# A change to a kernel

A Trainium2 kernel in raw Bass. Each change is traced through the code before it is run; then its result is given, and at the end why.

## The inputs

From the reference program:

~~~python
D_MODEL = 1024
BATCH = 1
SEQ = 256
DEPTH = 2
GRID_W = 64
CTX_LEN = 256
QBLK = 128
EPS = 1e-6
NEG_INF = -1e30
ROPE_DIM = 64
ROPE_BASE = 10000.0
N_MOD = 9
FFN_DIM = 2816
FFN_RES = 0.5
N_BRANCH = 3
DIFF_D = 64
DIFF_HEADS = D_MODEL // (2 * DIFF_D)
DIFF_V = 2 * DIFF_D
WIN_HEAD_DIM = 64
WIN_Q_HEADS = D_MODEL // WIN_HEAD_DIM
WIN_KV_HEADS = WIN_Q_HEADS // 4
WIN_GROUP = WIN_Q_HEADS // WIN_KV_HEADS
WINDOW = 128
WIN_SCALE = WIN_HEAD_DIM ** -0.5
MLA_HEADS = D_MODEL // 128
MLA_Q_RANK = 384
MLA_KV_RANK = 256
MLA_NOPE = 128
MLA_ROPE = ROPE_DIM
MLA_V = 128
MLA_SCALE = (MLA_NOPE + MLA_ROPE) ** -0.5
MIX_SPLITS = (
    DIFF_HEADS * 2 * DIFF_D,
    DIFF_HEADS * 2 * DIFF_D,
    DIFF_HEADS * DIFF_V,
    WIN_Q_HEADS * WIN_HEAD_DIM,
    WIN_KV_HEADS * WIN_HEAD_DIM,
    WIN_KV_HEADS * WIN_HEAD_DIM,
    MLA_Q_RANK,
    MLA_KV_RANK,
    MLA_ROPE,
    N_BRANCH * D_MODEL,
)
MIX_IN = sum(MIX_SPLITS)
_drawn_inputs = setup_inputs
def setup_inputs(seed: int = 0) -> dict:
    key = jax.random.key(seed)
    ks = jax.random.split(key, 19)
    nrm = lambda k, shape, scale: scale * jax.random.normal(k, shape, jnp.float32)
    return {
        'x': nrm(ks[0], (BATCH, SEQ, D_MODEL), 1.0),
        'c': nrm(ks[1], (BATCH, D_MODEL), 1.0),
        'ctx': nrm(ks[2], (BATCH, CTX_LEN, D_MODEL), 1.0),
        'c_ctx': nrm(ks[3], (D_MODEL,), 1.0),
        'ada_w': nrm(ks[4], (DEPTH, D_MODEL, N_MOD * D_MODEL), 0.3 * D_MODEL ** -0.5),
        'ada_b': nrm(ks[5], (DEPTH, N_MOD * D_MODEL), 0.02),
        'norm_g': 1.0 + nrm(ks[6], (DEPTH, 6, D_MODEL), 0.02),
        'ffn_w_in': nrm(ks[7], (DEPTH, 2, D_MODEL, 2 * FFN_DIM), D_MODEL ** -0.5),
        'ffn_w_out': nrm(ks[8], (DEPTH, 2, FFN_DIM, D_MODEL), FFN_DIM ** -0.5),
        'mix_w_in': nrm(ks[9], (DEPTH, D_MODEL, MIX_IN), D_MODEL ** -0.5),
        'diff_lambda': nrm(ks[10], (DEPTH, 4, DIFF_D), 0.1),
        'diff_subln_g': 1.0 + nrm(ks[11], (DEPTH, DIFF_V), 0.02),
        'win_sink': nrm(ks[12], (DEPTH, WIN_Q_HEADS), 0.5),
        'mla_q_norm_g': 1.0 + nrm(ks[13], (DEPTH, MLA_Q_RANK), 0.02),
        'mla_kv_norm_g': 1.0 + nrm(ks[14], (DEPTH, MLA_KV_RANK), 0.02),
        'mla_w_uq': nrm(ks[15], (DEPTH, MLA_Q_RANK, MLA_HEADS * (MLA_NOPE + MLA_ROPE)), MLA_Q_RANK ** -0.5),
        'mla_w_ukv': nrm(ks[16], (DEPTH, MLA_KV_RANK, MLA_HEADS * (MLA_NOPE + MLA_V)), MLA_KV_RANK ** -0.5),
        'branch_w': nrm(ks[17], (DEPTH, N_BRANCH, D_MODEL, D_MODEL), D_MODEL ** -0.5),
        'mix_w_out': nrm(ks[18], (DEPTH, D_MODEL, D_MODEL), D_MODEL ** -0.5),
    }
def setup_inputs(seed=0):
    import zlib
    import numpy as np
    out = dict(_drawn_inputs(seed))
    spreads = {}
    factors = {'norm_g': 5.389,
     'diff_lambda': 5.383,
     'diff_subln_g': 8.0,
     'win_sink': 8.0,
     'mla_q_norm_g': 8.0,
     'mla_kv_norm_g': 8.0}
    for name, (base, spread) in spreads.items():
        noise = np.random.default_rng([zlib.crc32(name.encode()), seed]).standard_normal(out[name].shape)
        drawn = base * np.exp(spread * noise) if base else spread * noise
        out[name] = jnp.asarray(drawn.astype(out[name].dtype))
    for name, factor in factors.items():
        out[name] = (out[name] * factor).astype(out[name].dtype)
    return out
~~~

## The kernel

This version passes the check below. Parts that the changes do not touch are left out, as marked.

~~~python
import itertools
from contextlib import ExitStack
import numpy as np
import concourse.bass as bass
from concourse import mybir
F32 = mybir.dt.float32
F32R = mybir.dt.float32r
ALU = mybir.AluOpType
ACT = mybir.ActivationFunctionType
AX_X = mybir.AxisListType.X
P = 128
D = 1024
KC = D // P
S = 256
T = 512
LAYERS = 2
FFN = 2816
FC = FFN // P
N_MOD = 9
GRID_W = 64
# ... lines 21 to 25 left out
QC, KVC = Q_RANK // P, KV_RANK // P
# ... lines 27 to 29 left out
SILU = "silu_and_others"
EXP_TANH = "exp_and_others"
RAW = 4
SPLIT = 2
BANKS = 2
SCORE, TURN, OUT = 2, 6, 7
TOKEN_BANKS = {("v_b", 0): [2, 3], ("v_a", 0): [4, 5, 2, 3], ("v_b", 1): [4, 5], ("v_a", 1): [2, 3, 4, 5],
               ("uv", 0): [2, 3, 4, 5, 6, 7, 4, 5]}
STAT, ADA_BANK = 6, 7
HALF_STAT = 7
HEAD = 8
BATCHES = 2
# ... lines 42 to 48 stand in the diff
        self.c, self.step, self.i = c, step, i
    def plus(self, k):
        return Idx(self.c + k, self.step, self.i)
    def val(self, extra=0):
        if isinstance(self.i, int):
# ... lines 54 to 65 left out
def wait(eng, sem, value):
    if isinstance(value, int) and value <= 0:
        return
    eng.wait_ge(sem, value)
# ... lines 70 to 76 left out
class Phase:
    def __init__(self, kind, layer, src=None, tokens=None, first=0, iters=0, groups=0, tiles=0, adds=None,
                 sub=None, post=None, pre=None, vectors=(), per_tile=1, dst=None, cols=0, x=None,
                 kpg=0, mode=None, blocks=0, nq=0, r=0, inside=(), scale=1.0, side=(), after=None, span=None,
                 head=False, fresh=False, products=(), half=False):
        self.kind, self.layer, self.src, self.tokens, self.first = kind, layer, src, tokens, first
        self.iters, self.groups, self.tiles, self.adds = iters, groups, tiles, dict(adds or {})
        self.sub, self.post, self.pre, self.vectors = sub, post, pre, vectors
        self.per_tile, self.dst, self.cols, self.x, self.kpg = per_tile, dst, cols, x, kpg
        self.mode, self.blocks, self.nq, self.r, self.inside = mode, blocks, nq, r, inside
        self.scale, self.side, self.after = scale, side, after
        self.span = slice(*(span or (0, tokens)))
        self.head, self.fresh, self.products, self.halved = head, fresh, products, half
# ... lines 90 to 112 left out
def make_plan():
# ... lines 114 to 131 left out
        first_half.products = (add("y", layer, span=(S, T), **kw),)
# ... lines 133 to 139 left out
    for layer in range(LAYERS):
        last = layer == LAYERS - 1
        nq = S if last else T
        def ffn(sub, tokens, post, pre, head=None):
            made = vectors[(layer, sub)]
            first = 0
            if head:
                products = add("head", layer, src="ffn_in", sub=sub, tokens=S, iters=1, groups=HEAD, tiles=HEAD,
# ... lines 148 to 164 left out
        for half in range(2):
            products = (
# ... lines 167 to 215 left out
    for ph in plan:
        ph.g, ph.n, ph.half, ph.at, ph.heads = g, n, pairs, dict(at), heads
# ... lines 218 to 246 left out
    for ph in plan:
# ... lines 248 to 250 left out
    for ph in plan:
        ph.overlapped = id(ph) in insiders
    products = [ph for ph in plan if ph.iters]
    products[0].peel_first = True
    next(ph for ph in products if ph.kind == "rope").peel_first = True
    products[-1].peel_last = True
    return plan, g
def build(nc, io, silu_rows, x_kept, out):
    plan, all_groups = make_plan()
    lambda_init = [0.8 - 0.6 * float(np.exp(-0.3 * l)) for l in range(LAYERS)]
    with ExitStack() as ctx:
        def sb(name, shape, dt=F32):
            return ctx.enter_context(nc.sbuf_tensor(name, shape, dt))
# ... lines 264 to 269 left out
        cos = sb("cos", [P, S])
        sin = sb("sin", [P, S])
        ident = sb("ident", [P, P])
        mask = sb("mask", [P, 2, P])
# ... lines 274 to 279 left out
        mods = sb("mods", [P, LAYERS, N_MOD, KC, 2])
        ada_b = sb("ada_b", [P, LAYERS, N_MOD, KC, 2])
        norm_g = sb("norm_g", [P, LAYERS, 6, KC, 2])
        cvec = sb("cvec", [P, KC, 2])
        subg = sb("subg", [P, LAYERS])
        lat_g = sb("lat_g", [P, LAYERS, QC + KVC])
        dlam = sb("dlam", [64, LAYERS, 4])
# ... lines 287 to 290 left out
        sink = sb("sink", [P, LAYERS, 16])
# ... lines 292 to 302 left out
        def at(name, shape, offset, dt=F32):
            assert offset + int(np.prod(shape[1:])) * 4 <= arena_bytes, name
            return nc.alloc_sbuf_tensor_at(name, shape, dt, offset=arena_at + offset)
        KB = 1024
        shift_w = at("shift_w", [P, KC, D], 0)
        scale_w = at("scale_w", [P, KC, D], 32 * KB)
# ... lines 309 to 323 left out
        v_a = at("v_a", [P, 4, D], 32 * KB)
# ... lines 325 to 330 left out
        v_c = at("v_c", [P, 4, D], 56 * KB)
# ... lines 332 to 349 left out
        ident_r = at("ident_r", [P, P], 110 * KB, F32R)
        mask_r = at("mask_r", [P, 2, P], 110 * KB + 512, F32R)
        ps = ctx.enter_context(nc.psum_tensor("ps", [P, 8, 512], F32))
        def sem(name):
# ... lines 354 to 363 stand in the diff
        silu_rows_made = sem("silu_rows_made")
        silu_rows_stored = sem("silu_rows_stored")
        c_all_loaded = sem("c_all_loaded")
        c_spread = sem("c_spread")
        hi_ready = sem("hi_ready")
        lo_ready = sem("lo_ready")
        group_used = sem("group_used")
        bank_free = [sem(f"bank_free{b}") for b in range(HEAD)]
        first_shift = sem("first_shift")
        shifts_made = sem("shifts_made")
        ada_dot = sem("ada_dot")
        done = {name: sem(f"{name}_done") for name in (
# ... lines 376 to 379 left out
        rope_mul = sem("rope_mul")
        x_stored = sem("x_stored")
        x_back = sem("x_back")
        mask_rounded = sem("mask_rounded")
        tanh_made = sem("tanh_made")
        first_done = sem("first_done")
        acc_zero = sem("acc_zero")
        lam_sum = sem("lam_sum")
        lam_exp = sem("lam_exp")
        dve_step = sem("dve_step")
        stored = sem("stored")
        block = ctx.enter_context(nc.Block())
# ... lines 392 to 481 left out
        c_all = work[:, 0:4, :].rearrange("p c n -> p (c n)")
        products = work[:, 4:8, :].rearrange("p (s c) n -> p s (c n)", s=2)
# ... lines 484 to 513 left out
        def of_c(t, ph, b):
            pair, half = divmod(b, ph.nq // S)
# ... lines 516 to 526 left out
        def act_attention(act, ph):
# ... lines 528 to 539 left out
            def turned_copy(u, n):
# ... lines 541 to 543 left out
                act.activation(turned(ph, u, n)[:, 0:nk], ps[:, TURN, 0:nk], ACT.Copy).then_inc(done["pt"], 1)
# ... lines 545 to 599 left out
        def dve_attention(dve, ph, step):
# ... lines 601 to 616 left out
            def normalize(u):
# ... lines 618 to 621 left out
                if ph.mode == "a":
# ... lines 623 to 625 left out
                    dve.scalar_tensor_tensor(p0, p1, cf[:, e:e + 1], p0, ALU.mult, ALU.add).then_inc(done["prob"], 1)
# ... lines 627 to 631 left out
                dve.tensor_scalar(p1, p1, rc[:, e, 1:2], None, ALU.mult).then_inc(done["prob"], 1)
            def squares(b):
                dve.wait_ge(done["yraw"], base(ph, "yraw") + b + 1)
                for t in range(rows):
                    part = yraw[:, b % 2, t * P:(t + 1) * P]
                    step(dve.scalar_tensor_tensor(ya[:, b, 0:P], part, 1.0, part, ALU.mult, ALU.mult,
                                                  accum_out=ysum[:, b, t:t + 1]))
                sums, inverses = ysum[:, b, 0:rows], rch[:, b, 0:rows, 0]
                step(dve.tensor_tensor(sums, sums, inverses, ALU.mult))
                dve.tensor_tensor(sums, sums, inverses, ALU.mult).then_inc(done["ysq"], 1)
# ... lines 642 to 676 left out
        def pe_attention(pe, ph):
# ... lines 678 to 739 left out
            def turn_output(b):
# ... lines 741 to 743 left out
                for t in range(ph.nq // P):
                    cs = slice(t * P, (t + 1) * P)
                    last = pe.transpose(ps[:, TURN, cs], yraw[:, b % 2, cs], ident[:, :])
# ... lines 747 to 766 left out
        def pool_attention(pool, ph):
            nq = ph.nq
            yield
            for s in range(ph.steps):
                for b in ended(ph, s - 4):
# ... lines 772 to 774 left out
                    factors = yfac[:, b % 2, 0:rows].unsqueeze(2).to_broadcast([P, rows, P])
                    pool.tensor_tensor(part, part, factors, ALU.mult).then_inc(done["yscaled"], 1)
# ... lines 777 to 782 left out
        @block.sync
        def _(sp):
            sp.dma_start(cvec[:, :, :], io["cvec"]).then_inc(c_loaded, 16)
            sp.dma_start(c_all[:, :], io["c_rows"].to_broadcast([P, 2 * D])).then_inc(c_all_loaded, 16)
# ... lines 787 to 811 stand in the diff
                    g = Idx(ph.g + j, ph.groups, i)
                    wait(sp, lo_ready, g.val(1 - RAW))
                    src, n = source(ph, i, j)
                    sp.dma_start(raw[:, g.ring(RAW), 0:n], src).then_inc(raw_loaded[g.ring(RAW)], 16)
            for ph in plan:
# ... lines 817 to 819 left out
                elif ph.iters:
                    run(sp, ph, lambda i, ph=ph: group_loads(ph, i))
            for b in range(BATCHES):
                some = slice(b * KC // BATCHES, (b + 1) * KC // BATCHES)
                sp.wait_ge(done["x"], base(plan[-1], "x") + b + 1)
                sp.dma_start(out[:, some, :], x[:, some, 0:S]).then_inc(stored, 16)
            sp.wait_ge(stored, 16 * BATCHES)
        @block.gpsimd
        def _(pool):
# ... lines 829 to 836 left out
            def spill(ph):
                pool.wait_ge(done["x"], residual(ph, KC - 1))
                many = S if ph.layer == LAYERS - 1 else T
                pool.dma_start(x_kept[:, :, 0:many], x[:, :, 0:many]).then_inc(x_stored, 16)
            def load_ada(block):
                index = block.val()
                src = io["ada_rows"][index] if isinstance(index, int) else \
                    io["ada_rows"][bass.ds(index, 1)].rearrange("o p n -> (o p) n")
                slot = block.ring(ADA_RING)
                pool.dma_start(ada[:, slot, :], src).then_inc(ada_loaded[slot], 16)
            def spread_c(ph, first):
                pool.wait_ge(done["xlo"], base(ph, "xlo"))
                pool.wait_ge(silu_rows_stored, 16)
                pool.dma_start(c_all[:, :], silu_rows.to_broadcast([P, 2 * D])).then_inc(c_spread, 16)
# ... lines 851 to 853 left out
            def feed_modulation_vectors(ph):
                first = ada_order.index(ph.vectors[0]) * KC
                spread_c(ph, first)
                def body(i):
                    for j in range(ADA_RING):
                        block = Idx(first + j, ADA_RING, i)
                        pool.wait_ge(ada_dot, Idx(2 * (first + j + 1), 2 * ADA_RING, i).val())
                        load_ada(block.plus(ADA_RING))
                with pool.Fori(0, len(ph.vectors) * KC // ADA_RING - 1) as i:
                    body(i)
            def cosine(ph, i, j):
# ... lines 865 to 868 left out
                pool.tensor_tensor(acc[:, r.ring(2) * S:(r.ring(2) + 1) * S],
                                   tmp[:, r.ring(2), 0:S], cos[:, :], ALU.mult).then_inc(rope_mul, 1)
            def pool_tiles(region):
                for ph in region.inside:
                    if ph.kind == "latnorm":
                        for tick in range(ticks_of(ph)):
                            yield
                    else:
                        for j in range(ph.tiles):
                            yield
# ... lines 879 to 885 stand in the diff
            for ph in plan:
                if ph.kind == "ffn_in" and ph.vectors:
                    feed_modulation_vectors(ph)
                if ph.kind == "norm" and ph.halved:
                    for part in ph.products:
# ... lines 891 to 905 left out
                        for j in range(ph.tiles):
                            add_square(Idx(base(ph, "sq") + j, ph.tiles, i), j % 2, ph.span)
                    run(pool, ph, body)
                if ph.kind == "attn" and ph.mode == "a":
# ... lines 910 to 916 stand in the diff
                            block = side_block(ph, i * ph.tiles + j) if ph.side else None
                            if block is not None and side_start(ph) <= block < side_start(ph) + KC - ADA_RING:
                                pool.wait_ge(ada_dot, 2 * (block + 1))
                                load_ada(Idx(block + ADA_RING, 0, 0))
# ... lines 921 to 927 left out
        @block.scalar
        def _(act):
# ... lines 930 to 941 left out
            def inverse(bank, cols, width, stat, name="stat"):
# ... lines 943 to 945 left out
                act.activation(dst, ps[:, bank, cols], ACT.Ln, bias=eps[:, 0:1], scale=1.0 / width)\
# ... lines 947 to 959 left out
            def act_tile(ph, i, j):
# ... lines 961 to 979 left out
                elif ph.dst == "lat":
                    c = ph.first + j
                    if c == 0:
                        act.wait_ge(done["made"], base(ph, "made"))
                        act.activation(ident_r[:, :], ident[:, :], ACT.Copy)
                        act.activation(mask_r[:, :, :], mask[:, :, :], ACT.Copy).then_inc(mask_rounded, 1)
# ... lines 986 to 1052 left out
            def token_tiles(ph, i):
                dst = {"v_a": v_a, "v_b": v_b, "uv": v_c}[ph.src]
                act.wait_ge(group_used, last_group(ph, i, 0).val(1))
                for t in token_blocks(ph):
                    act.activation(dst[:, t, i * ph.cols:(i + 1) * ph.cols],
                                   ps[:, token_bank(ph, i, t), 0:ph.cols], ACT.Copy).then_inc(done["vk"], 1)
# ... lines 1059 to 1073 left out
            def normed_high(ph, c):
                l, sub = ph.pre
                act.wait_ge(done["scaled"], base(ph, "scaled") + c + 1)
                for s in streams(ph.span):
                    last = act.activation(xhi[:, c, sl(s)], work[:, c, sl(s)], ACT.Identity,
                                          bias=mods[:, l, 3 * sub, c, s:s + 1])
                last.then_inc(done["xhi"], 1)
            def act_norm(ph):
                inverse(HALF_STAT, ph.span, D, base(ph, "stat") + 1)
# ... lines 1083 to 1088 left out
                inverse(HALF_STAT, ph.span, D, base(ph, "stat") + 2)
                yield
                yield
                for c in range(0, KC, 2):
                    normed_high(ph, c)
                    normed_high(ph, c + 1)
                    yield
            use_table(SILU)
# ... lines 1097 to 1103 stand in the diff
                tk = ph.tokens
                if ph.kind == "norm" and ph.halved:
                    beside(act_norm(ph), itertools.chain(*[act_products(part) for part in ph.products]))
                elif ph.overlapped:
                    pass
                elif ph.kind == "norm":
                    if ph.post:
                        inverse(STAT, ph.span, D, base(ph, "stat") + 1)
                    if ph.pre:
                        for c in range(KC):
                            if ph.post:
                                act.wait_ge(done["x"], residual(ph, c))
                            elif c == 0:
                                act.wait_ge(x_loaded, 16)
                            if c < 2:
                                wait(act, done["acc"], base(ph, "acc"))
                            else:
                                act.wait_ge(done["xsum"], base(ph, "xsum") + c - 1)
                            act.activation(tmp[:, c % 2, 0:tk], x[:, c, 0:tk], ACT.Square)\
                               .then_inc(done["xsq"], 1)
# ... lines 1124 to 1131 stand in the diff
                    def body(i, ph=ph, tk=tk):
                        for j in range(2):
                            g = Idx(ph.g + 2 * j, ph.groups, i)
                            split_hi(g.plus(1))
# ... lines 1136 to 1138 left out
                            act.activation(tmp[:, 0, 0:tk], ps[:, a.ring(BANKS), 0:tk], ACT.Silu)\
# ... lines 1140 to 1148 left out
                elif ph.kind == "y":
                    use_table(LN_EXP)
                    if ph is lambda_beside:
                        act.wait_ge(lam_sum, 1)
                        act.activation(elam[:, :, :], ps[:, STAT, 0:2 * LAYERS].rearrange("p (l n) -> p l n", n=2),
# ... lines 1154 to 1194 left out
        def _(dve):
# ... lines 1196 to 1202 left out
            def step(ins):
                nonlocal steps
                ins.then_inc(dve_step, 1)
                steps += 1
                dve.wait_ge(dve_step, steps)
            def low(ph, c):
                tk = ph.tokens
                dve.wait_ge(done["mhi"], base(ph, "mhi") + c + 1)
                dve.scalar_tensor_tensor(mlo[:, c, 0:tk], merged[:, c, 0:tk], 0.5, mhi[:, c, 0:tk].bitcast(F32),
                                         ALU.mult, ALU.subtract).then_inc(done["mlo"], 1)
            def dve_tile(ph, i, j):
# ... lines 1214 to 1233 left out
                elif ph.kind == "ymerge":
# ... lines 1235 to 1241 left out
                    dve.scalar_tensor_tensor(dst, sig[:, j, 0:tk], 1.0, out, ALU.add, ALU.mult).then_inc(free, 1)
# ... lines 1243 to 1246 left out
            def dve_latnorm(ph):
                for t, (first, tk, width) in enumerate([(0, ph.tokens, Q_RANK), (QC, T, KV_RANK)]):
                    n = bank(ph, 0, t)
                    dve.wait_ge(done["lln"], base(ph, "lln") + t + 1)
                    dve.tensor_scalar(lsq[:, first, 0:tk], ps[:, n.ring(BANKS), 0:tk], -0.5 / width, -0.5 * EPS,
                                      ALU.mult, ALU.add).then_inc(bank_free[n.ring(BANKS)], 1)
                    yield
            def latents_scaled(ph):
# ... lines 1255 to 1260 left out
                def scaled(c, tk, dst):
                    dve.scalar_tensor_tensor(lat[:, c, 0:tk], lat[:, c, 0:tk], lat_g[:, ph.layer, c:c + 1], dst,
                                             ALU.mult, ALU.mult).then_inc(done["lt"], 1)
# ... lines 1264 to 1299 left out
            def dve_tiles(region):
                for ph in region.inside:
                    if ph.kind == "latnorm":
                        yield from dve_latnorm(ph)
                    else:
                        side = latents_scaled(ph.after) if ph.after else None
                        for j in range(ph.tiles):
                            for half in dve_tile(ph, 0, j):
# ... lines 1308 to 1341 stand in the diff
                                          dlam[:, l, 2 * n + 1:2 * n + 2], ALU.mult).then_inc(consts_made, 1)
                for l in range(LAYERS):
                    step(dve.tensor_scalar(subg[:, l:l + 1], subg[:, l:l + 1], 1.0 - lambda_init[l], None, ALU.mult))
                step(dve.tensor_scalar(nsink[:, :, :], sink[:, :, :], -1.0, None, ALU.mult))
            def residual_ready(ph):
                l, sub = ph.post
# ... lines 1348 to 1350 left out
            def gated(ph, c):
                dve.tensor_tensor(work[:, c, ph.span], work[:, c, ph.span], inv[:, ph.span], ALU.mult)\
# ... lines 1353 to 1357 left out
            def scaled(ph, c):
                l, sub = ph.pre
                for s in streams(ph.span):
                    last = dve.scalar_tensor_tensor(work[:, c, sl(s)], x[:, c, sl(s)],
                                                    mods[:, l, 3 * sub + 1, c, s:s + 1], inv[:, sl(s)],
                                                    ALU.mult, ALU.mult)
                last.then_inc(done["scaled"], 1)
            def normed_low(ph, c):
                l, sub = ph.pre
                dve.wait_ge(done["xhi"], base(ph, "xhi") + c + 1)
                for s in streams(ph.span):
                    last = dve.scalar_tensor_tensor(xlo[:, c, sl(s)], work[:, c, sl(s)],
                                                    mods[:, l, 3 * sub, c, s:s + 1],
                                                    xhi[:, c, sl(s)].bitcast(F32), ALU.add, ALU.subtract)
                last.then_inc(done["xlo"], 1)
            def residual_added(ph, b):
                many = [P, KC // BATCHES, S]
                dve.tensor_tensor(batch(work, ph, b), batch(work, ph, b),
                                  inv[:, ph.span].unsqueeze(1).to_broadcast(many), ALU.mult).then_inc(done["gated"], 1)
# ... lines 1377 to 1413 left out
            def ada_block(block):
                slot = block.ring(ADA_RING)
                dve.wait_ge(c_spread, 16 * spreads)
                dve.wait_ge(ada_loaded[slot], block.lap(ADA_RING, 1) * 16)
                for s in range(2):
# ... lines 1419 to 1422 left out
                    dve.scalar_tensor_tensor(products[:, s, :], ada[:, slot, :], 1.0, c_all[:, s * D:(s + 1) * D],
                                             ALU.mult, ALU.mult, accum_out=to).then_inc(ada_dot, 1)
# ... lines 1425 to 1433 left out
            def finish_vectors(ph):
# ... lines 1435 to 1437 left out
                span = slice(2 * (FIRST_ADA * KC + first), 2 * (FIRST_ADA * KC + last))
# ... lines 1439 to 1445 left out
            for ph in plan:
                tk = ph.tokens
                if ph.kind == "norm" and ph.halved:
                    beside(dve_norm(ph), itertools.chain(*[dve_products(part) for part in ph.products]))
                elif ph.overlapped:
                    pass
                elif ph.kind == "norm":
                    if ph.post:
                        newton(step, dve, base(ph, "inv") + 1, STAT, ph.span, D)
# ... lines 1455 to 1460 left out
                        for c in range(KC):
                            if c + 1 < KC:
                                gated(ph, c + 1)
                            added(ph, c)
# ... lines 1465 to 1479 stand in the diff
                elif ph.kind == "ffn_in":
                    def body(i, count, first, ph=ph, tk=tk):
                        for j in range(2):
                            g = Idx(ph.g + 2 * j, ph.groups, i)
# ... lines 1484 to 1489 left out
                            dve.tensor_tensor(tmp[:, 1, 0:tk], tmp[:, 0, 0:tk], ps[:, b.ring(BANKS), 0:tk],
                                              ALU.mult).then_inc(bank_free[b.ring(BANKS)], 1)
# ... lines 1492 to 1503 left out
                    start, block = 0, ada_order.index(ph.vectors[0]) * KC
                    while start < ph.iters:
# ... lines 1506 to 1509 left out
                        if end - start > 1:
                            with dve.Fori(start, end) as i:
                                body(i, count, block - start * count)
                        else:
                            body(start, count, block - start * count)
                        block += (end - start) * count
                        start = end
                    finish_vectors(ph)
                elif ph.kind == "y":
# ... lines 1519 to 1522 left out
                    if ph is lambda_beside:
                        dve.wait_ge(lam_exp, 1)
                        for l in range(LAYERS):
                            step(dve.scalar_tensor_tensor(lam[:, l:l + 1], elam[:, l, 1:2], lambda_init[l],
                                                          elam[:, l, 0:1], ALU.subtract, ALU.subtract))
                elif ph.kind in ("rope", "plain") and not ph.overlapped:
                    if 0 in ph.side:
                        spreads += 1
                    for i in range(ph.iters):
                        for j in range(ph.tiles):
                            for half in dve_tile(ph, i, j):
                                pass
                            block = side_block(ph, i * ph.tiles + j + 1) if ph.side else None
                            if block is not None:
                                ada_block(Idx(block, 0, 0))
# ... lines 1538 to 1560 left out
        @block.tensor
        def _(pe):
            def shift_products(blocks):
                pe.wait_ge(silu_c, 1)
                for block in blocks:
                    if block % ADA_PAIR == 0:
                        pe.wait_ge(shift_w_loaded[block // ADA_PAIR], 16)
                    for c in range(KC):
                        last = pe.matmul(ps[:, ADA_BANK, 2 * block:2 * block + 2],
                                         shift_w[:, block, c * P:(c + 1) * P], cvec[:, c, :],
                                         start=c == 0, stop=c == KC - 1)
                last.then_inc(first_shift, 1)
            def stat(ph, before):
                wait(pe, done["refined"], base(ph, "inv") + before)
                wait(pe, done["pt"], base(ph, "pt"))
                pe.matmul(ps[:, STAT, 0:ph.tokens], ones[:, :], acc[:, 0:ph.tokens], start=True, stop=True)\
                  .then_inc(done["stat"], 1)
            def group_pieces(ph, j):
                if ph.src == "ffn_out":
                    tile, part = divmod(j, 3)
# ... lines 1581 to 1649 left out
            def token_products(ph, i, j):
# ... lines 1651 to 1655 left out
                for low in range(2):
# ... lines 1657 to 1659 left out
                    for t in blocks:
# ... lines 1661 to 1663 left out
                        for c in range(ph.kpg):
# ... lines 1665 to 1667 left out
                            cols = slice(c * ph.cols, (c + 1) * ph.cols)
                            tokens = slice(t * P, (t + 1) * P)
# ... lines 1670 to 1682 left out
            def pe_norm(ph):
                def total(parts):
                    for part in parts:
                        last = pe.matmul(ps[:, HALF_STAT, ph.span], ones[:, :], part, start=part is parts[0],
# ... lines 1687 to 1702 left out
            for ph in plan:
                if ph.kind == "norm" and ph.halved:
                    beside(pe_norm(ph), itertools.chain(*[pe_products(part) for part in ph.products]))
                elif ph.overlapped:
                    pass
                elif ph.kind == "norm":
# ... lines 1709 to 1716 stand in the diff
                            pe.wait_ge(done["xsq"], base(ph, "xsq") + c + 1)
# ... lines 1718 to 1724 stand in the diff
                elif ph.kind == "v":
                    wait(pe, done["exp"], base(ph, "exp"))
                    wait(pe, done["pt"], base(ph, "pt"))
                    wait(pe, done["yback"], base(ph, "yback"))
# ... lines 1729 to 1733 left out
                elif ph.iters and not ph.overlapped:
                    if ph is lambda_beside:
                        pe.wait_ge(consts_made, 2 + 2 * LAYERS)
                        pe.wait_ge(done["refined"], 1)
                        pe.matmul(ps[:, STAT, 0:2 * LAYERS], ones[0:64, :],
# ... lines 1739 to 1749 left out
def blocked(w):
    *lead, k, m = w.shape
    n = len(lead)
    w = w.reshape(*lead, k // P, P, m // P, P)
    w = w.transpose(*range(n), n + 2, n + 1, n, n + 3)
    return w.reshape(*lead, m // P, P, k)
def by_rows(w, cols, kpg):
    l, k, m = w.shape
    w = w.reshape(l, k // P // kpg, kpg, P, m // cols, cols)
    return w.transpose(0, 4, 1, 3, 2, 5).reshape(l, -1, P, kpg * cols)
def layout(x, c, ctx, c_ctx, ada_w, ada_b, norm_g, ffn_w_in, ffn_w_out, mix_w_in, diff_lambda, diff_subln_g,
           win_sink, mla_q_norm_g, mla_kv_norm_g, mla_w_uq, mla_w_ukv, branch_w, mix_w_out):
    L = LAYERS
    a = {}
# ... lines 1764 to 1774 stand in the diff
    ab = blocked(ffn_w_in).reshape(L, 2, 2, FC, P, D).transpose(0, 1, 3, 2, 4, 5)
    a["ffn_in"] = ab.reshape(L, 2, 2 * FC, P, D)
    a["ffn_out"] = blocked(ffn_w_out)
    cuts = np.cumsum([D, D, D, D, 256, 256, Q_RANK, KV_RANK, ROPE])
    aq, ak, av, bq, bk, bv, cq, ckv, ckr, gates = np.split(mix_w_in, cuts, axis=-1)
    a["qk_a"] = np.concatenate([blocked(aq), blocked(ak)], 1)
    a["v_a"] = by_rows(av, 512, 2)
    bq = bq.reshape(L, D, 2, 2, 4, 64).transpose(0, 1, 2, 4, 3, 5).reshape(L, D, D)
    a["qk_b"] = np.concatenate([blocked(bq), blocked(bk)], 1)
    a["v_b"] = by_rows(bv, 256, 4)
    a["c_lat"] = np.concatenate([blocked(cq), blocked(ckv), blocked(np.concatenate([ckr, ckr], -1))], 1)
    uq = mla_w_uq.reshape(L, Q_RANK, 8, 192)
    uq = np.concatenate([uq[..., :128].reshape(L, Q_RANK, D), uq[..., 128:].reshape(L, Q_RANK, 512)], -1)
    a["uq"] = blocked(uq).reshape(L, 6, 2, P, Q_RANK).transpose(0, 1, 3, 2, 4).reshape(L, 6, P, 2 * Q_RANK)
    ukv = mla_w_ukv.reshape(L, KV_RANK, 8, 256)
    uk = blocked(ukv[..., :128].reshape(L, KV_RANK, D))
    a["uk"] = uk.reshape(L, 4, 2, P, KV_RANK).transpose(0, 1, 3, 2, 4).reshape(L, 4, P, 2 * KV_RANK)
    a["uv"] = by_rows(ukv[..., 128:].reshape(L, KV_RANK, D), 512, 2)
    bw = branch_w.reshape(L, 3, D, D)
    win = bw[:, 1].reshape(L, 2, 2, 4, 64, D).transpose(0, 1, 3, 2, 4, 5).reshape(L, D, D)
    bw = np.stack([bw[:, 0], win, bw[:, 2]], 1)
    gates = gates.reshape(L, D, 3, D).transpose(0, 2, 1, 3)
    a["merge"] = np.stack([blocked(gates), blocked(bw)], 3).reshape(L, 3, 2 * KC, P, D)
    a["wo"] = blocked(mix_w_out)
    a["subg"] = diff_subln_g.T
    lat_g = np.concatenate([mla_q_norm_g, mla_kv_norm_g], -1)
    a["lat_g"] = lat_g.reshape(L, QC + KVC, P).transpose(2, 0, 1)
    a["dlam"] = diff_lambda.transpose(2, 0, 1)
    a["sink"] = win_sink.reshape(L, 2, 2, 4).transpose(0, 1, 3, 2).reshape(1, L * 16)
    token = np.arange(S)
    quarter = ROPE // 4
    freq = (1.0 / (np.float32(10000.0) ** (np.arange(quarter, dtype=np.float32) / np.float32(quarter))))
    freq = freq.astype(np.float32)
    row, col = (token // GRID_W).astype(np.float32), (token % GRID_W).astype(np.float32)
    angles = np.concatenate([freq[:, None] * row] * 2 + [freq[:, None] * col] * 2, 0).astype(np.float32)
    sign = np.where(np.arange(ROPE) // quarter % 2 == 0, -1.0, 1.0)[:, None].astype(np.float32)
    a["cos"] = np.concatenate([np.cos(angles)] * 2, 0).astype(np.float32)
    a["sin"] = np.concatenate([np.sin(angles) * sign] * 2, 0).astype(np.float32)
    a["ident"] = np.eye(P, dtype=np.float32)
    i = np.arange(P)
    later, earlier = i[None, :] > i[:, None], i[None, :] < i[:, None]
    a["mask"] = np.where(np.stack([later, earlier], 1), np.float32(NEG), np.float32(0.0)).astype(np.float32)
    return {name: np.ascontiguousarray(t) for name, t in a.items()}
def kernel(**inputs):
# ... lines 1819 to 1822 left out
    io = {name: nc.dram_tensor(f"in_{name}", t.shape, F32, kind="ExternalInput").ap()
# ... lines 1824 to 1831 left out
~~~

## The check

Each version is built for the chip and then run in the instruction-level simulator with its race detector on. The run must end, and the outputs must be finite and agree with the reference within bounds. A version can fail by a data race, a semaphore race, a deadlock, NaN or inf, wrong values, a read of memory that it has not written, or a refusal by the build. The simulator fills memory that was never written with NaN and refuses most reads of bytes that still belong to an earlier tile.

## Change 1, to the kernel above

~~~diff
--- before.py
+++ after.py
@@ -42,7 +42,6 @@
 GROUP = 1024
 FIRST_ADA = 2
 ADA_PAIR = 2
-PE_SHIFTS = KC - ADA_PAIR
 ADA_RING = 2
 class Idx:
     def __init__(self, c, step, i):
@@ -354,10 +353,11 @@
             return ctx.enter_context(nc.semaphore(name))
         raw_loaded = [sem(f"raw_loaded{s}") for s in range(RAW)]
         shift_w_loaded = [sem(f"shift_w_loaded{s}") for s in range(KC // ADA_PAIR)]
-        scale_w_loaded = [sem(f"scale_w_loaded{s}") for s in range(KC // ADA_PAIR)]
+        scale_w_loaded = [sem(f"scale_w_loaded{s}") for s in range(KC)]
         ada_loaded = [sem(f"ada_loaded{s}") for s in range(ADA_RING)]
         x_loaded = sem("x_loaded")
         c_loaded = sem("c_loaded")
+        biases_loaded = sem("biases_loaded")
         consts_loaded = sem("consts_loaded")
         consts_made = sem("consts_made")
         silu_c = sem("silu_c")
@@ -787,25 +787,18 @@
             def load_shift_w(pair):
                 some = slice(pair * ADA_PAIR, (pair + 1) * ADA_PAIR)
                 sp.dma_start(shift_w[:, some, :], io["shift_w"][pair]).then_inc(shift_w_loaded[pair], 16)
-            def load_scale_w(pair):
-                some = slice(pair * ADA_PAIR, (pair + 1) * ADA_PAIR)
-                sp.dma_start(scale_w[:, some, :], io["scale_w"][pair]).then_inc(scale_w_loaded[pair], 16)
-            load_scale_w(0)
-            load_shift_w(0)
-            load_scale_w(1)
+            def load_scale_w(block):
+                sp.dma_start(scale_w[:, block, :], io["scale_w"][block]).then_inc(scale_w_loaded[block], 16)
+            for block in range(KC // 2):
+                load_scale_w(block)
             sp.dma_start(x[:, :, :], io["x"]).then_inc(x_loaded, 16)
-            load_scale_w(2)
-            small = [(ada_b, "ada_b"), (norm_g, "norm_g"), (dlam, "dlam"), (subg, "subg"), (lat_g, "lat_g"),
-                     (cos, "cos"), (sin, "sin"), (ident, "ident"), (mask, "mask")]
-            for dst, name in small:
-                sp.dma_start(dst[tuple([slice(None)] * len(dst.shape))], io[name]).then_inc(consts_loaded, 16)
-            sp.dma_start(sink[:, :, :].rearrange("p l n -> p (l n)"),
-                         io["sink"].to_broadcast([P, LAYERS * 16])).then_inc(consts_loaded, 16)
-            load_shift_w(1)
-            load_scale_w(3)
-            load_shift_w(3)
-            load_shift_w(2)
-            sp.wait_ge(silu_rows_made, 1)
+            for block in range(KC // 2, KC):
+                load_scale_w(block)
+            sp.dma_start(ada_b[:, :, :, :, :], io["ada_b"]).then_inc(biases_loaded, 16)
+            sp.dma_start(norm_g[:, :, :, :, :], io["norm_g"]).then_inc(biases_loaded, 16)
+            for pair in range(KC // ADA_PAIR):
+                load_shift_w(pair)
+            sp.wait_ge(silu_rows_made, 2)
             sp.dma_start(silu_rows, c_all[0:1, :]).then_inc(silu_rows_stored, 16)
             def group_loads(ph, i):
                 for j in range(ph.groups):
@@ -879,7 +872,13 @@
                             if ph.kind == "rope":
                                 cosine(ph, 0, j)
                             yield
-            pool.wait_ge(x_loaded, 16)
+            pool.wait_ge(shift_w_loaded[-1], 16)
+            small = [(dlam, "dlam"), (subg, "subg"), (lat_g, "lat_g"), (cos, "cos"), (sin, "sin"), (ident, "ident"),
+                     (mask, "mask")]
+            for dst, name in small:
+                pool.dma_start(dst[tuple([slice(None)] * len(dst.shape))], io[name]).then_inc(consts_loaded, 16)
+            pool.dma_start(sink[:, :, :].rearrange("p l n -> p (l n)"),
+                           io["sink"].to_broadcast([P, LAYERS * 16])).then_inc(consts_loaded, 16)
             for j in range(ADA_RING):
                 load_ada(Idx(j, 0, 0))
             zeros = 0
@@ -910,7 +909,7 @@
                     interleave(ph, pool_attention(pool, ph), pool_tiles(ph))
                 if ph.kind == "rope" and not ph.overlapped:
                     if base(ph, "rope") == 0:
-                        pool.wait_ge(consts_loaded, 160)
+                        pool.wait_ge(consts_loaded, 128)
                     def body(i, ph=ph):
                         for j in range(ph.tiles):
                             cosine(ph, i, j)
@@ -1097,7 +1096,9 @@
             act.wait_ge(c_loaded, 16)
             act.activation(cvec[:, :, :], cvec[:, :, :], ACT.Silu).then_inc(silu_c, 1)
             act.wait_ge(c_all_loaded, 16)
-            act.activation(c_all[:, :], c_all[:, :], ACT.Silu).then_inc(silu_rows_made, 1)
+            for s in range(2):
+                row = c_all[:, s * D:(s + 1) * D]
+                act.activation(row, row, ACT.Silu).then_inc(silu_rows_made, 1)
             use_table(LN_EXP)
             act.wait_ge(consts_made, 2)
             for ph in plan:
@@ -1124,8 +1125,9 @@
                         inverse(STAT, ph.span, D, base(ph, "xsum") + KC, "xsum")
                         if not ph.post:
                             split_hi(Idx(0, 0, 0))
-                            act.wait_ge(shifts_made, 1)
                         for c in range(KC):
+                            if not ph.post:
+                                act.wait_ge(shifts_made, c // ADA_PAIR + 1)
                             normed_high(ph, c)
                 elif ph.kind == "ffn_in":
                     use_table(SILU)
@@ -1308,34 +1310,25 @@
                                 if side:
                                     next(side, None)
                                 yield
-            def first_dots(w, m, block):
-                for s in range(2):
-                    step(dve.scalar_tensor_tensor(products[:, s, :], w[:, block, :], 1.0,
-                                                  c_all[:, s * D:(s + 1) * D], ALU.mult, ALU.mult,
-                                                  accum_out=mods[:, 0, m, block, s:s + 1]))
             def first_scales():
-                dve.wait_ge(silu_rows_made, 1)
                 for block in range(KC):
-                    if block % ADA_PAIR == 0:
-                        dve.wait_ge(scale_w_loaded[block // ADA_PAIR], 16)
-                    first_dots(scale_w, 1, block)
-                dve.wait_ge(consts_loaded, 160)
+                    dve.wait_ge(scale_w_loaded[block], 16)
+                    for s in range(2):
+                        dve.wait_ge(silu_rows_made, s + 1)
+                        step(dve.scalar_tensor_tensor(products[:, s, :], scale_w[:, block, :], 1.0,
+                                                      c_all[:, s * D:(s + 1) * D], ALU.mult, ALU.mult,
+                                                      accum_out=mods[:, 0, 1, block, s:s + 1]))
+                dve.wait_ge(biases_loaded, 32)
                 step(dve.tensor_tensor(mods[:, 0, 1, :, :], mods[:, 0, 1, :, :], ada_b[:, 0, 1, :, :], ALU.add))
                 step(scale_or_gate(dve, 0, 1))
-            def last_shifts():
-                dve.wait_ge(shift_w_loaded[-1], 16)
-                for block in range(PE_SHIFTS, KC):
-                    first_dots(shift_w, 0, block)
-                dve.wait_ge(silu_rows_stored, 16)
-            def shifts_biased():
-                some = mods[:, 0, 0, PE_SHIFTS:KC, :]
-                step(dve.tensor_tensor(some, some, ada_b[:, 0, 0, PE_SHIFTS:KC, :], ALU.add))
-                dve.wait_ge(first_shift, PE_SHIFTS // ADA_PAIR)
-                src = ps[:, ADA_BANK, 0:2 * PE_SHIFTS].rearrange("p (c n) -> p c n", n=2)
-                dve.tensor_tensor(mods[:, 0, 0, 0:PE_SHIFTS, :], src, ada_b[:, 0, 0, 0:PE_SHIFTS, :], ALU.add)\
+            def shift_biased(pair):
+                some = slice(pair * ADA_PAIR, (pair + 1) * ADA_PAIR)
+                dve.wait_ge(first_shift, pair + 1)
+                src = ps[:, ADA_BANK, 2 * some.start:2 * some.stop].rearrange("p (c n) -> p c n", n=2)
+                dve.tensor_tensor(mods[:, 0, 0, some, :], src, ada_b[:, 0, 0, some, :], ALU.add)\
                    .then_inc(shifts_made, 1)
-                dve.wait_ge(shifts_made, 1)
             def small_constants():
+                dve.wait_ge(consts_loaded, 128)
                 for l in range(LAYERS):
                     for n in range(2):
                         dve.tensor_tensor(dprod[:, l, n:n + 1], dlam[:, l, 2 * n:2 * n + 1],
@@ -1465,15 +1458,19 @@
                     if ph.pre:
                         newton(step, dve, base(ph, "inv") + (2 if ph.post else 1), STAT, ph.span, D)
                         if not ph.post:
-                            last_shifts()
+                            dve.wait_ge(silu_rows_stored, 16)
                         scaled(ph, 0)
                         scaled(ph, 1)
                         if not ph.post:
-                            shifts_biased()
+                            shift_biased(0)
                             split_lo(Idx(0, 0, 0))
                         for c in range(KC):
                             if c + 2 < KC:
                                 scaled(ph, c + 2)
+                                if not ph.post and c % ADA_PAIR == 0:
+                                    shift_biased(c // ADA_PAIR + 1)
+                            if not ph.post:
+                                dve.wait_ge(shifts_made, c // ADA_PAIR + 1)
                             normed_low(ph, c)
                     if not ph.post:
                         small_constants()
@@ -1709,8 +1706,6 @@
                     if ph.post:
                         pe.wait_ge(done["acc"], base(ph, "acc"))
                         stat(ph, 0)
-                    else:
-                        shift_products(range(ADA_PAIR))
                     if ph.pre:
                         wait(pe, done["refined"], base(ph, "inv") + (1 if ph.post else 0))
                         for c in range(KC):
@@ -1718,7 +1713,7 @@
                             pe.matmul(ps[:, STAT, 0:ph.tokens], ones[:, :], tmp[:, c % 2, 0:ph.tokens],
                                       start=c == 0, stop=c == KC - 1).then_inc(done["xsum"], 1)
                     if not ph.post:
-                        for first in range(ADA_PAIR, PE_SHIFTS, ADA_PAIR):
+                        for first in range(0, KC, ADA_PAIR):
                             shift_products(range(first, first + ADA_PAIR))
                 elif ph.kind == "attn":
                     interleave(ph, pe_attention(pe, ph), pe_tiles(ph))
@@ -1764,11 +1759,8 @@
     a["x"] = np.concatenate([x[0], ctx[0]], 0).T.reshape(KC, P, T).transpose(1, 0, 2)
     a["cvec"] = np.stack([c[0], c_ctx], -1).reshape(KC, P, 2).transpose(1, 0, 2)
     a["c_rows"] = np.concatenate([c[0], c_ctx])[None, :]
-    by_columns = blocked(ada_w[0][:, :D]).reshape(-1, ADA_PAIR, P, D).transpose(0, 2, 1, 3)
-    by_outputs = ada_w[0][:, :D].T.reshape(-1, ADA_PAIR, P, D).transpose(0, 2, 1, 3)
-    on_pe = PE_SHIFTS // ADA_PAIR
-    a["shift_w"] = np.concatenate([by_columns[:on_pe], by_outputs[on_pe:]], 0)
-    a["scale_w"] = ada_w[0][:, D:2 * D].T.reshape(-1, ADA_PAIR, P, D).transpose(0, 2, 1, 3)
+    a["shift_w"] = blocked(ada_w[0][:, :D]).reshape(-1, ADA_PAIR, P, D).transpose(0, 2, 1, 3)
+    a["scale_w"] = ada_w[0][:, D:2 * D].T.reshape(-1, P, D)
     a["ada_rows"] = ada_w.transpose(0, 2, 1).reshape(-1, P, D)[FIRST_ADA * KC:]
     a["ada_b"] = np.repeat(ada_b.reshape(L, N_MOD, KC, P).transpose(3, 0, 1, 2)[..., None], 2, -1)
     a["norm_g"] = np.repeat(norm_g.reshape(L, 6, KC, P).transpose(3, 0, 1, 2)[..., None], 2, -1)
~~~

### Trace

1. Hunks in order.
- `PE_SHIFTS` goes.
- `scale_w_loaded` grows from 4 to 8 semaphores; `biases_loaded` is new.
- SP: scale blocks load singly around `x`, then `ada_b` and `norm_g`, then four shift pairs; the store waits `silu_rows_made` at 2.
- Pool: waits `shift_w_loaded[-1]`, then issues eight small loads; the rope wait becomes 128.
- ACT: two Silu halves of `c_all`; the `shifts_made` wait becomes per pair.
- DVE: `first_scales` is rewritten, `last_shifts` and `shifts_biased` are removed, `shift_biased(pair)` is new, and `small_constants` waits 128.
- DVE norm loop: pair biases are interleaved with `scaled` and `normed_low`.
- PE: all four pairs run after the xsum matmuls, into `ADA_BANK` (bank 7).
- Layout: `shift_w` is all by columns; `scale_w` becomes [8, P, D].

2. Layout shapes. `blocked` on [1024, 1024] gives [8, 128, 1024]; the reshape and transpose give [4, 128, 2, 1024], which matches `shift_w[:, some, :]` with two blocks. `ada_w[0][:, D:2*D].T.reshape(-1, P, D)` is [8, 128, 1024], and `io["scale_w"][block]` fills `scale_w[:, block, :]`. For scale block 3, partition p holds output 384+p over all k, multiplied by `c_all` over k. The values are right. For shifts, `lhsT` is `shift_w[:, block, c*P:(c+1)*P]` with k on partitions and the moving operand is `cvec[:, c, :]`; the output is 128 by 2. This formula now serves all eight blocks, writing columns 0 to 15.

3. Counts. `biases_loaded` gets two DMAs, 32, and the wait is 32. The pool list has seven names plus sink, 8 × 16 = 128; both waits say 128. The old list was nine plus sink, 160. Each wait asks for the complete total, so partial DMA counts cannot satisfy it. `silu_rows_made` is incremented only by ACT, one half each; DVE waits 1 then 2 for s = 0 and 1, and SP waits 2. Each half is finished before it is read.

4. Do the removed early waits expose a constant? `ada_b` and `norm_g` are used by the `first_scales` additions after `biases_loaded` 32 on the same engine. `dlam`, `subg` and `sink` are read in `small_constants` behind 128. `cos` is read on Pool behind its rope wait. The ACT copies of `ident` and `mask` sit behind `done["made"]`, produced in a later phase. `lat_g` is read by DVE after `small_constants`. The consumers in the shown lines are covered; the mask users in the omitted attention lines cannot be checked.

5. Is there a cycle of waits? SP issues every scale and shift load before waiting for `silu_rows_made`. ACT makes that from `c_all_loaded`, issued first on SP. PE's pairs wait for `silu_c`, loads and earlier xsum inputs. DVE's `silu_rows_stored` wait depends on SP and ACT only. Pool's `shift_w_loaded[-1]` depends on a DMA with no upstream wait. No cycle is found here.

6. Does `scaled` overwrite live `c_all`? `scaled(ph, 0)` writes `work[:, 0]`, which is part of `c_all`. The line `dve.wait_ge(silu_rows_stored, 16)` precedes it, and the DVE dots that read `c_all` have passed `step`. For c = 4 and up, `work` overlaps `products`, whose last writes also passed `step`. This is closed by those lines.

7. Trace the norm loop. Before it: `scaled(0)`, `scaled(1)`, `shift_biased(0)`. At c = 0: `scaled(2)`, then `shift_biased(1)`; `normed_low(0)` needs `shifts_made` 1. At c = 1: `scaled(3)`, need 1. At c = 2: `scaled(4)`, `shift_biased(2)`, need 2. At c = 4: `shift_biased(3)`, need 3. At c = 6 and 7 there is no further bias; need 4, and four increments exist. ACT uses the same thresholds, so `mods` of chunk c is written before either reader. The DVE self-read is guarded by the semaphore, as a same-engine read-after-write requires.

8. Could `xhi` writes hit `shift_w` while PE still reads it? Formerly ACT waited for all shifts. Now `normed_high(0)` may run while pairs 1 to 3 are unread. The address of `xhi` is in omitted lines, so this stays undecided and carries no weight.

9. PSUM bank 7. PE runs `for first in range(0, KC, ADA_PAIR): shift_products(range(first, first + ADA_PAIR))`. Pair 0 writes `ps[:, 7, 0:4]` and increments `first_shift` to 1; pair 1 writes columns 4 to 7 as soon as `shift_w_loaded[1]` is 16. DVE's `shift_biased(0)` waits `first_shift` ≥ 1 and reads `ps[:, ADA_BANK, 0:4]` on all 128 partitions.
What orders that read against pair 1's writes? PE has no wait on `shifts_made`; its only waits in `shift_products` are `silu_c` and the load. DVE waits only for its own pair. Nothing does, so the accesses are concurrent. The same holds for read 1 against pair 2 and read 2 against pair 3; read 3 is last and clean.

10. Are the disjoint columns enough? For values, yes: each block's `start` clears written-bits over the bank but leaves data, and each block's accumulation finishes before the next begins on PE, so sums survive. For access, no: the Trainium skill's PSUM page states that a TensorE write and a VectorE access to one bank and one 32-partition quadrant at once collide even at disjoint columns, and that the hardware does not stall. Both sides use all four quadrants of bank 7. The old code waited `first_shift` ≥ `PE_SHIFTS // ADA_PAIR` = 3, the end of every PE shift, before its single read; that protection left with `shifts_biased`.

11. Can the timing really meet? Each shift pair is 1 MiB, so loads arrive spaced by a few microseconds, and PE writes pair k+1 whenever its load lands. DVE reaches `shift_biased(0)` after sixteen dots and the Newton steps, during or after those arrivals. An overlap is possible, not certain; a detector working on ordering needs no actual overlap. One working only on bytes would see disjoint columns.

12. Weighing. Counts, layout, deadlock and the visible `work` reuse close. The remaining fault is the unordered use of bank 7 by PE pairs 1 to 3 and DVE `shift_biased(0)` to `(2)`; it is a PSUM bank conflict met in the first norm phase. The doubt is whether the detector takes the bank or the bytes as its unit. The forecast is a data race, with passing a sizeable alternative.

Verdict before the run: it fails with a data race (chance of passing: 42 in 100).

### Result

The version failed with a data race.

~~~text
PsumBankConflict: PSUM bank conflict (core 0): DVE READ(ps) and the earlier PE WRITE(ps) both use PSUM bank 7, partitions 0-31, and nothing orders them: the earlier instruction is PE instruction #40 and engine DVE is only synchronized with PE instructions through #24.
Prior Instruction I-11554 :  PE Matmult out=[dt.float32@ps_set+3590:[[4096, 128], [1, 2]]] in=[dt.float32@cvec_set+14:[[16, 128], [1, 2]], dt.float32@shift_w_49_set+3968:[[8192, 128], [1, 128]]] start_tensor_calc=False stop_tensor_calc=True tile_size=(128, 128) tile_position=(0, 0)  update:S[first_shift]++1
Current Instruction I-6703 : DVE TensorTensor wait:S[first_shift]>=1 out=[dt.float32@mods_set:[[288, 128], [1, 4]]] in=[dt.float32@ps_set+3584:[[4096, 128], [1, 4]], dt.float32@ada_b_set:[[288, 128], [1, 4]]] op=AluOpType.add  update:S[shifts_made]++1
~~~

## Trying a fix

Step 9 found this: PE #40, writing `ps_set+3590` (bank 7, block 3), ends pair 1, while DVE's `first_shift` ≥ 1 covers PE only through #24. A repair needs ordering or separate banks; a bank per pair, 2 to 5, covers every pair and keeps the per-pair start.

~~~diff
--- before.py
+++ after.py
@@ -1325,5 +1325,5 @@
                 some = slice(pair * ADA_PAIR, (pair + 1) * ADA_PAIR)
                 dve.wait_ge(first_shift, pair + 1)
-                src = ps[:, ADA_BANK, 2 * some.start:2 * some.stop].rearrange("p (c n) -> p c n", n=2)
+                src = ps[:, SCORE + pair, 2 * some.start:2 * some.stop].rearrange("p (c n) -> p c n", n=2)
                 dve.tensor_tensor(mods[:, 0, 0, some, :], src, ada_b[:, 0, 0, some, :], ALU.add)\
                    .then_inc(shifts_made, 1)
@@ -1564,5 +1564,5 @@
                         pe.wait_ge(shift_w_loaded[block // ADA_PAIR], 16)
                     for c in range(KC):
-                        last = pe.matmul(ps[:, ADA_BANK, 2 * block:2 * block + 2],
+                        last = pe.matmul(ps[:, SCORE + block // ADA_PAIR, 2 * block:2 * block + 2],
                                          shift_w[:, block, c * P:(c + 1) * P], cvec[:, c, :],
                                          start=c == 0, stop=c == KC - 1)
~~~

Each `shift_biased(pair)` now reads a bank whose only PE writes precede the `first_shift` count it awaits. Banks 2 to 5 likely have no earlier user, and later PE work likely waits for `xhi` or `xlo`, which follow `shifts_made`. The main risk is hidden by left-out addresses: `xhi`, `xlo` or the split weights could overlie `shift_w` while later pairs still read it. That overlap seems less likely than a pass. Chance of passing: 79 in 100.

The patched version passed the check.

The pass confirms that a bank per pair removes the conflict and that no further fault shows in the simulator; it was not run on a chip. The patch cures the fault, keeps the per-pair start and adds no wait. The forecast's "whose only PE writes" holds for this phase alone: `TOKEN_BANKS` puts later products into banks 2 to 5. Its view of earlier users, of the waits before later PE work in those banks and of the `xhi` and `xlo` addresses guesses at left-out lines.

## Why change 1 failed

The deciding rule, from the message and the Trainium skill's PSUM page, is that two engines conflict by bank and 32-partition quadrant, whatever the columns. The previous kernel read the shifts once, after `first_shift` reached `PE_SHIFTS // ADA_PAIR` = 3, when all its PE shifts had ended. On a chip, accesses that overlap raise `PSUM_COLLISION`, status 1004, and the reads are mostly wrong; whether these would overlap was not run.

The trace in hindsight. The forecast was right, and steps 9 and 10 decided it. One detail slips: step 5 has the `c_all` load issued first on SP, but the `cvec` load precedes it; both come before any wait on SP, so its conclusion stands.

The result settles the doubt of steps 11 and 12: the checker works by bank and quadrant and needs no shared bytes.

Step 8 rested on the left-out address of `xhi` and gave no verdict. The patched version keeps the per-pair ACT waits and passed, so the simulator raised nothing there. Step 4 left the mask users in omitted lines open; the patched version leaves the constant loads and their waits as change 1 made them, and nothing was raised there either.

To carry over. When one wait for the end of a series of matmuls is split into a wait per part, check whether TensorE may still be writing later parts into the PSUM bank and 32-partition quadrant that VectorE or ScalarE now accesses. Disjoint columns give no protection; a separate bank per part, as here, does, and so does a wait that orders the accesses.
